# A change to a kernel

A Trainium2 kernel in raw Bass. Each change is traced through the code before it is run; then its result is given, and at the end why.

## The inputs

From the reference program:

~~~python
D_MODEL = 1024
BATCH = 1
SEQ = 1024
DEPTH = 1
DEC_BATCH = 1
DEC_SEQ = 32
PAST_LEN = 256
CHUNK = 64
N_HEADS_ATT = 16
HEAD_DIM = 64
ATT_WIDTH = N_HEADS_ATT * HEAD_DIM
ATT_SCALE = HEAD_DIM ** -0.5
Q_BLOCK = 128
SSM_EXPAND = 2
D_INNER = SSM_EXPAND * D_MODEL
SSM_HEAD_DIM = 64
N_HEADS_SSM = D_INNER // SSM_HEAD_DIM
N_GROUPS = 8
D_STATE = 128
CONV_W = 4
CONV_DIM = D_INNER + 2 * N_GROUPS * D_STATE
D_FF = 4 * D_MODEL
D_PROJ = 3 * ATT_WIDTH + N_HEADS_ATT + D_INNER + CONV_DIM + N_HEADS_SSM + 2 * D_MODEL
EPS = 1e-6
kernel_name = 'fox_ssd_hybrid_stream_step'
_drawn_inputs = setup_inputs
def setup_inputs(seed: int = 0) -> dict:
    key = jax.random.key(seed)
    ks = jax.random.split(key, 32)
    f32 = jnp.float32
    def nrm(k, shape, scale):
        return jax.random.normal(k, shape, f32) * scale
    dt0 = jnp.exp(jax.random.uniform(ks[16], (DEPTH, N_HEADS_SSM), f32, np.log(1e-3), np.log(1e-1)))
    return {
        'x_prompt': nrm(ks[0], (BATCH, SEQ, D_MODEL), 1.0),
        'x_sample': nrm(ks[1], (DEC_BATCH, DEC_SEQ, D_MODEL), 1.0),
        'cache_k': nrm(ks[2], (DEPTH, DEC_BATCH, PAST_LEN, N_HEADS_ATT, HEAD_DIM), 1.0),
        'cache_v': nrm(ks[3], (DEPTH, DEC_BATCH, PAST_LEN, N_HEADS_ATT, HEAD_DIM), 1.0),
        'cache_logf': jax.nn.log_sigmoid(3.0 + nrm(ks[4], (DEPTH, DEC_BATCH, PAST_LEN, N_HEADS_ATT), 0.5)),
        'state_conv': nrm(ks[5], (DEPTH, DEC_BATCH, CONV_W - 1, CONV_DIM), 1.0),
        'state_ssm': nrm(ks[6], (DEPTH, DEC_BATCH, N_HEADS_SSM, SSM_HEAD_DIM, D_STATE), 0.1),
        'norm1_w': 1.0 + nrm(ks[7], (DEPTH, D_MODEL), 0.02),
        'w_in': nrm(ks[8], (DEPTH, D_MODEL, D_PROJ), D_MODEL ** -0.5),
        'b_f': 3.0 + nrm(ks[9], (DEPTH, N_HEADS_ATT), 0.3),
        'q_norm_w': 1.0 + nrm(ks[10], (DEPTH, HEAD_DIM), 0.02),
        'k_norm_w': 1.0 + nrm(ks[11], (DEPTH, HEAD_DIM), 0.02),
        'conv_w': nrm(ks[12], (DEPTH, CONV_W, CONV_DIM), 0.5),
        'conv_b': nrm(ks[13], (DEPTH, CONV_DIM), 0.02),
        'dt_bias': dt0 + jnp.log(-jnp.expm1(-dt0)),
        'A_log': jnp.log(jax.random.uniform(ks[14], (DEPTH, N_HEADS_SSM), f32, 1.0, 16.0)),
        'D_skip': 1.0 + nrm(ks[15], (DEPTH, N_HEADS_SSM), 0.1),
        'ssm_norm_w': 1.0 + nrm(ks[17], (DEPTH, D_INNER), 0.02),
        'w_pa': nrm(ks[18], (DEPTH, ATT_WIDTH, D_MODEL), ATT_WIDTH ** -0.5),
        'w_pb': nrm(ks[19], (DEPTH, D_INNER, D_MODEL), D_INNER ** -0.5),
        'w_out': nrm(ks[20], (DEPTH, D_MODEL, D_MODEL), D_MODEL ** -0.5),
        'norm2_w': 1.0 + nrm(ks[21], (DEPTH, D_MODEL), 0.02),
        'w_up': nrm(ks[22], (DEPTH, D_MODEL, D_FF), D_MODEL ** -0.5),
        'w_down': nrm(ks[23], (DEPTH, D_FF, D_MODEL), D_FF ** -0.5),
    }
def setup_inputs(seed=0):
    import zlib
    import numpy as np
    out = dict(_drawn_inputs(seed))
    spreads = {}
    factors = {'cache_logf': 64.0,
     'q_norm_w': 25.447,
     'k_norm_w': 7.646,
     'ssm_norm_w': 5.325,
     'norm2_w': 3.241}
    for name, (base, spread) in spreads.items():
        noise = np.random.default_rng([zlib.crc32(name.encode()), seed]).standard_normal(out[name].shape)
        drawn = base * np.exp(spread * noise) if base else spread * noise
        out[name] = __import__('jax').numpy.asarray(drawn.astype(out[name].dtype))
    for name, factor in factors.items():
        out[name] = (out[name] * factor).astype(out[name].dtype)
    return out
~~~

## The kernel

This version passes the check below. Parts that the changes do not touch are left out, as marked.

~~~python
from contextlib import ExitStack
import numpy as np
import concourse.bass as bass
# ... lines 4 to 10 stand in the diff
P = 128
D = 1024
KB = D // P
TP = 1024
TS = 32
PAST = 256
T = TP + TS
NT = TP // P
TW = (NT + 1) * P
TT = T // 3
H = 16
HD = 64
DI = 2048
HS = 32
G = 8
N = 128
GH = HS // G
GW = DI // G
CW = 4
CD = DI + 2 * G * N
FF = 4 * D
KEYS = TP + PAST + TS
FS = 512
EPS = 1e-6
NEG = -1e30
C_Q, C_K, C_V, C_F = 0, D, 2 * D, 3 * D
C_Z = C_F + H
C_X = C_Z + DI
C_B = C_X + DI
C_C = C_B + G * N
C_DT = C_X + CD
C_GA = C_DT + HS
DPROJ = C_GA + 2 * D
PW = 256
class Chain:
    def __init__(self, eng, sem):
        self.eng, self.sem, self.base, self.n = eng, sem, 0, 0
    def __call__(self, ins):
        ins.then_inc(self.sem, 1)
        self.n += 1
        self.eng.wait_ge(self.sem, self.base + self.n)
    def enter(self, i, per):
        self.base, self.n, self.per = i * per, 0, per
    def leave(self):
        assert self.n == self.per, (self.n, self.per)
class Core:
    def __init__(self, nc, ctx):
# ... lines 58 to 65 stand in the diff
        self.wlo = [ctx.enter_context(nc.sbuf_tensor(f"w_lo{b}", [P, KB * PW], F32R)) for b in range(2)]
        self.passed = ctx.enter_context(nc.semaphore("passed"))
    def semaphores(self, ctx, tag):
        held = []
        def clear():
            self.nc.clear_and_free_semaphores(held)
            self.nc.all_engine_barrier()
        ctx.callback(clear)
        def new(name):
            held.append(self.nc.alloc_semaphore(f"{tag}_{name}"))
            return held[-1]
        return new
    def hold(self, eng, sem, value):
        eng.wait_ge(sem, value)
        eng.sem_inc(self.passed, 1)
def loop(eng, count, body):
    for i in range(count):
        body(i, i == count - 1)
def constants(core):
    nc = core.nc
    with ExitStack() as ctx:
        made = core.semaphores(ctx, "const")("made")
        block = ctx.enter_context(nc.Block())
        @block.gpsimd
# ... lines 90 to 105 stand in the diff
    with ExitStack() as ctx:
        sb = lambda n, s, dt=F32: ctx.enter_context(nc.sbuf_tensor(f"{tag}_{n}", s, dt))
        sem = core.semaphores(ctx, f"{tag}")
        rows = sb("rows", [P, NT + 1, D])
        junk = sb("junk", [P, D])
        ss = sb("ss", [P, NT + 1])
        wb = sb("wb", [P, D])
        loaded = [sem(f"loaded{t}") for t in range(NT + 1)]
        w_loaded, summed, rooted, scaled = sem("w_loaded"), sem("summed"), sem("rooted"), sem("scaled")
        turned, hi_made, lo_made, padded = sem("turned"), sem("hi_made"), sem("lo_made"), sem("padded")
        mean_made, inverted, p_loaded, p_split = sem("mean_made"), sem("inverted"), sem("panel_loaded"), sem("panel_split")
        block = ctx.enter_context(nc.Block())
        def half_tiles(t):
            n = rows_of(t)
            return [(2 * t + half, slice(4 * half, 4 * half + 4),
                     core.banks[:, (2 * t + half) % 4, 0:4 * n].rearrange("p (k n) -> p k n", k=4)) for half in range(2)]
        @block.sync
        def _(sp):
            sp.dma_start(rows[:, 0, :], srcs[0][0:P, :]).then_inc(loaded[0], 16)
            sp.dma_start(wb[:], norm_w.to_broadcast([P, D])).then_inc(w_loaded, 16)
            for t in range(1, NT):
                sp.dma_start(rows[:, t, :], srcs[0][t * P:(t + 1) * P, :]).then_inc(loaded[t], 16)
            sp.dma_start(rows[0:TS, NT, :], srcs[1]).then_inc(loaded[NT], 16)
            sp.dma_start(core.raw[:].rearrange("p (k m) -> p k m", k=KB), following.rearrange("(k p) m -> p k m", p=P)).then_inc(p_loaded, 16)
        @block.scalar
        def _(act):
            for t in range(NT + 1 + 2 * AHEAD):
                if t == NT + 1:
                    act.wait_ge(p_loaded, 16)
                    nc.scalar.activation(core.whi[0][:], core.raw[:], ACT.Copy).then_inc(p_split, 1)
                if t <= NT:
                    n = rows_of(t)
                    act.wait_ge(loaded[t], 16)
                    if t:
                        act.wait_ge(summed, t)
                    nc.scalar.activation(junk[0:n, :], rows[0:n, t, :], ACT.Square, accum_out=ss[0:n, t:t + 1]).then_inc(summed, 1)
                if 0 <= t - AHEAD <= NT:
                    r = t - AHEAD
                    n = rows_of(r)
                    act.wait_ge(mean_made, r + 1)
                    nc.scalar.activation(ss[0:n, r:r + 1], ss[0:n, r:r + 1], ACT.Sqrt).then_inc(rooted, 1)
                s = t - 2 * AHEAD
                if s >= 0:
                    for i, blocks, bank in half_tiles(s):
                        act.wait_ge(turned, i + 1)
                        nc.scalar.activation(hi[:, blocks, s * P:s * P + rows_of(s)], bank, ACT.Copy).then_inc(hi_made, 1)
        @block.vector
        def _(dve):
            nc.vector.memset(hi[:, :, T + TS:TW].bitcast(F32), 0.0).then_inc(padded, 1)
            def mean(t):
                n = rows_of(t)
                dve.wait_ge(summed, t + 1)
                nc.vector.tensor_scalar(ss[0:n, t:t + 1], ss[0:n, t:t + 1], 1.0 / D, EPS, ALU.mult, ALU.add).then_inc(mean_made, 1)
            def scale(t):
                n = rows_of(t)
                dve.wait_ge(rooted, t + 1)
                nc.vector.reciprocal(ss[0:n, t:t + 1], ss[0:n, t:t + 1]).then_inc(inverted, 1)
                dve.wait_ge(inverted, t + 1)
                nc.vector.scalar_tensor_tensor(out=rows[0:n, t, :], in0=rows[0:n, t, :], scalar=ss[0:n, t:t + 1], in1=wb[0:n, :],
                                               op0=ALU.mult, op1=ALU.mult).then_inc(scaled, 1)
            dve.wait_ge(w_loaded, 16)
            for t in range(NT + 1 + 2 * AHEAD):
                if t <= NT:
# ... lines 169 to 178 left out
            nc.vector.tensor_copy(hi[:, :, T:T + TS], lo[:, :, TP:T].bitcast(F32)).then_inc(padded, 1)
# ... lines 180 to 182 left out
        def _(pe):
            for t in range(NT + 1):
                n = rows_of(t)
                pe.wait_ge(scaled, t + 1)
                for half in range(2):
# ... lines 188 to 190 left out
                    for k in range(4):
                        kb = 4 * half + k
                        last = nc.tensor.transpose(core.banks[:, i % 4, k * n:(k + 1) * n],
                                                   rows[0:n, t, kb * P:(kb + 1) * P], core.ident[0:n, 0:n])
# ... lines 195 to 197 left out
        self.core, self.nc, self.rounds, self.banks = core, core.nc, rounds, banks
# ... lines 199 to 229 left out
        bank = self.core.banks[:, self.banks[n % len(self.banks)], 0:PW]
# ... lines 231 to 414 left out
class Decays:
# ... lines 416 to 419 left out
        self.core, self.nc, self.hi, self.lo = core, core.nc, hi, lo
# ... lines 421 to 424 left out
        self.v, self.e, self.u, self.c, self.both = (sb(f"dec_{n}", [R, T]) for n in ("v", "e", "u", "c", "both"))
# ... lines 426 to 435 left out
        self.at = {}
# ... lines 437 to 454 left out
    def dve(self, dve, n):
        nc, FR, DR, core = self.nc, self.FR, self.DR, self.core
        v, e, u, l, c, both, acum, at = self.v, self.e, self.u, self.l, self.c, self.both, self.acum, self.at
# ... lines 458 to 496 left out
        elif n == 15:
# ... lines 498 to 505 left out
            step(nc.vector.tensor_tensor(diag[DR, :, :], core.ident[DR, DR].rearrange("p (h o) -> p h o", o=1).to_broadcast([HS, HS, NT + 1]),
# ... lines 507 to 526 left out
        nc, at = self.nc, self.at
# ... lines 528 to 541 left out
        nc, DR, v, e, at = self.nc, self.DR, self.v, self.e, self.at
# ... lines 543 to 567 left out
    def pe(self, pe, n):
        nc, core, DR, R, at = self.nc, self.core, self.DR, self.R, self.at
# ... lines 570 to 576 left out
        elif n == 6:
            for t in range(2):
                ins = nc.tensor.transpose(core.banks[0:H, 4, t * P:(t + 1) * P], self.past[:, t, :], core.ident[:])
            ins.then_inc(self.turned, 1)
        elif self.TURNS <= n < self.TURNS + NT + 1:
# ... lines 582 to 584 left out
            for s, x in enumerate((self.both, self.acum)):
                ins = nc.tensor.transpose(core.banks[0:m, t % 2, s * P:s * P + R], x[:, t * P:t * P + m], core.ident[0:R, 0:R])
# ... lines 587 to 590 left out
def project_qkv(core, hi, lo, w_in, norm_weights, q_to, k_to, v_to, *decay_args):
    nc = core.nc
    with ExitStack() as ctx:
        sb = lambda n, s, dt=F32: ctx.enter_context(nc.sbuf_tensor(f"qkv_{n}", s, dt))
        sem = core.semaphores(ctx, "qkv")
# ... lines 596 to 604 left out
        block = ctx.enter_context(nc.Block())
# ... lines 606 to 645 left out
class SiluTm:
    RING = 2
    def __init__(self, sb, sem, per, to_prompt, to_running):
# ... lines 649 to 651 left out
        self.tanhed, self.made = sem("z_tanhed"), sem("z_made")
# ... lines 653 to 659 left out
    def act(self, act, i, n):
        s = self.stream
        for k, t in s.mine(self, n):
# ... lines 663 to 666 left out
            if u >= 2:
                act.wait_ge(self.made, u - 1)
            s.nc.scalar.activation(self.tanh[u % 2][0:m, :], s.bank(n, m, PW), ACT.Tanh, scale=0.5).then_inc(self.tanhed, 1)
            s.nc.scalar.activation(self.stage[u % self.RING][0:m, :], s.bank(n, m, PW), ACT.Copy).then_inc(s.free, 1)
    def dve(self, dve, i, n):
        s = self.stream
        for k, t in s.mine(self, n):
# ... lines 674 to 677 left out
            s.nc.vector.scalar_tensor_tensor(out=x, in0=self.tanh[u % 2][0:m, :], scalar=1.0, in1=x,
                                             op0=ALU.add, op1=ALU.mult).then_inc(self.made, 1)
    def store(self, sp, u):
# ... lines 681 to 683 left out
        sp.wait_ge(self.made, u + 1)
# ... lines 685 to 721 left out
class ConvFm:
# ... lines 723 to 726 left out
    def __init__(self, sb, sem, per, conv_w, conv_b, state, to, tail_prompt, tail_running):
# ... lines 728 to 736 left out
        self.tanhed, self.made = sem("co_tanhed"), sem("co_made")
# ... lines 738 to 749 left out
    def start_pe(self, pe, bank):
        pe.wait_ge(self.p_loaded, 48)
        for j in range(2):
            ins = self.stream.nc.tensor.transpose(bank[:, 256 + j * P:256 + (j + 1) * P], self.rows[j][:], self.stream.core.ident[:])
        ins.then_inc(self.p_turned, 1)
    def start_act(self, act, bank=None):
# ... lines 756 to 758 left out
        bank = self.bank
# ... lines 760 to 763 left out
    def start_dve(self, dve):
# ... lines 765 to 767 left out
        dve.sem_inc(self.made, 1)
        dve.wait_ge(self.cleared, 2)
        dve.wait_ge(self.p_made, 3)
    def act(self, act, i, n):
        s, NB = self.stream, self.NB
        copy = s.nc.scalar.activation
        for k, m in self.ended(n - 4):
            B = (i * self.per + k) * 2 + m
            act.wait_ge(self.chain, 4 * B + 12)
            act.wait_ge(self.made, B + 1)
# ... lines 778 to 795 left out
    def dve(self, dve, i, n):
# ... lines 797 to 815 left out
        for k, m in self.ended(n - 5):
            B = (i * self.per + k) * 2 + m
            dve.wait_ge(self.tanhed, B + 1)
            s.nc.vector.scalar_tensor_tensor(out=self.co[m][:], in0=self.tanh[:], scalar=1.0, in1=self.co[m][:],
                                             op0=ALU.add, op1=ALU.mult).then_inc(self.made, 1)
    def sp(self, sp, i, n):
        for k, m in self.ended(n - 5):
            B = (i * self.per + k) * 2 + m
            self.stream.core.hold(sp, self.made, B + 2)
# ... lines 825 to 827 left out
    def finish_pe(self, pe, bank):
# ... lines 829 to 832 left out
        for st in range(2):
            ins = s.nc.tensor.transpose(bank[0:rows, 256 + st * P:256 + (st + 1) * P], self.tails[:, st, :, :].rearrange("p j m -> p (j m)"), s.core.ident[:])
# ... lines 835 to 934 left out
class Handover:
    ROWS, YR = 3, 3
    def __init__(self, core, ctx, gate_d, y_d, att_d, norm_w, state_to):
        self.core, self.nc = core, core.nc
        sb = lambda n, s, dt=F32: ctx.enter_context(core.nc.sbuf_tensor(f"hand_{n}", s, dt, side="right"))
        sem = core.semaphores(ctx, "hand")
# ... lines 941 to 965 left out
def branches(core, handed, rms, gates, w_pa, w_pb, merged, following):
    nc = core.nc
    ST = NT + 1
    with ExitStack() as ctx:
        sb = lambda n, s, dt=F32: ctx.enter_context(nc.sbuf_tensor(f"br_{n}", s, dt))
        sem = core.semaphores(ctx, "br")
# ... lines 972 to 980 left out
        block = ctx.enter_context(nc.Block())
# ... lines 982 to 1016 left out
        def _(pe):
            def turn(u):
# ... lines 1019 to 1023 left out
                for i, blocks, _, _ in halves(u):
                    if i >= 4:
                        core.hold(pe, t_lo, i - 3)
                    for k in range(4):
                        kb = blocks.start + k
                        ins = nc.tensor.transpose(core.banks[:, 4 + i % 4, k * n:(k + 1) * n], rows[u % 3][0:n, kb * P:(kb + 1) * P], core.ident[0:n, 0:n])
# ... lines 1030 to 1089 left out
def out_norm(core, merged, w_out, x_srcs, x2_to, norm2_w, hi, lo, following):
    nc = core.nc
    ST = NT + 1
    with ExitStack() as ctx:
        sb = lambda n, s, dt=F32: ctx.enter_context(nc.sbuf_tensor(f"out_{n}", s, dt))
        sem = core.semaphores(ctx, "out")
# ... lines 1096 to 1102 left out
        padded, meaned, rooted, inverted = sem("padded"), sem("meaned"), sem("rooted"), sem("inverted")
        m_hi, m_lo = sem("merged_hi"), sem("merged_lo")
        block = ctx.enter_context(nc.Block())
# ... lines 1106 to 1124 left out
        def _(pe):
            for n in range(END):
                if n < ST:
                    pe.wait_ge(m_lo, min(((n + 1) * P - 1) // TT, 2) + 1)
                if n == ST - 1:
                    pe.wait_ge(padded, 2)
# ... lines 1131 to 1137 left out
                for i, blocks, _, _ in halves(t):
                    if i >= 4:
                        core.hold(pe, t_lo, i - 3)
                    for k in range(4):
                        kb = blocks.start + k
                        ins = nc.tensor.transpose(core.banks[:, 4 + i % 4, k * m:(k + 1) * m], rows[t % 3][0:m, kb * P:(kb + 1) * P], core.ident[0:m, 0:m])
# ... lines 1144 to 1162 left out
        def _(dve):
# ... lines 1164 to 1168 left out
            nc.vector.memset(hi[:, :, T + TS:TW].bitcast(F32), 0.0).then_inc(padded, 1)
            dve.wait_ge(m_lo, 3)
            nc.vector.tensor_copy(hi[:, :, T:T + TS], lo[:, :, TP:T].bitcast(F32)).then_inc(padded, 1)
# ... lines 1172 to 1199 left out
def mlp(core, hi, lo, acc, w_up, w_down, x2_prompt, x2_running, y_prompt, y_running):
# ... lines 1201 to 1207 left out
    with ExitStack() as ctx:
        sb = lambda n, s, dt=F32: ctx.enter_context(nc.sbuf_tensor(f"mlp_{n}", s, dt))
        sem = core.semaphores(ctx, f"mlp")
# ... lines 1211 to 1231 left out
        block = ctx.enter_context(nc.Block())
# ... lines 1233 to 1359 left out
        def _(pe):
            pe.sem_inc(full, 1)
            def turn(i):
# ... lines 1363 to 1370 left out
                for k in range(4):
                    ins = nc.tensor.transpose(core.banks[0:rows_of(t), NB + i % 2, k * P:(k + 1) * P],
                                              acc[:, 4 * half + k, t * P:t * P + rows_of(t)], core.ident[:])
                ins.then_inc(turned, 1)
            def body(s, last):
                for j in range(4):
                    b = j % 2
                    pe.wait_ge(lo_made[b], 2 * s + j // 2 + 1)
                    kb, width = (KB, PW) if j < 2 else (FB, 512)
                    xh, xl = (hi, lo) if j < 2 else (uhi, ulo)
                    wh, wl = (w[b][:].rearrange("p (k m) -> p k m", k=kb) for w in (whi, wlo))
                    for t in range(UP if j < 2 else DOWN):
                        n = start_of[j] + t
                        m, r = down_tile(j, t, last) if j >= 2 else (t // 3, t % 3)
                        if j == 2 and t < 3:
                            pe.wait_ge(u_made, s * 2 * UP + 2 * UP + r)
                        pe.wait_ge(free, s * PER + n + 1)
                        passes = [(x, w, k) for k in range(kb) for x, w in ((xh, wh), (xh, wl), (xl, wh))]
                        for c, (x, w, k) in enumerate(passes):
                            ins = nc.tensor.matmul(core.banks[:, n % NB, 0:TT], w[:, k, m * P:(m + 1) * P], x[:, k, r * TT:(r + 1) * TT],
                                                   start=c == 0, stop=c == len(passes) - 1)
                        ins.then_inc(full, 1)
                        if last and j == 3:
                            for i in turns_at[t]:
                                turn(i)
            loop(pe, SLICES, body)
            for i in TAIL:
                turn(i)
def attention_z_xbc(core, hi, lo, w_in, z_d, xbc_d, conv, q_d, k_prompt, k_running, v_prompt, v_running, cache_k, cache_v,
                    aug_q, aug_k, att_d):
    nc = core.nc
    AUG = 4
    KX = HD + AUG
    ST = NT + 1
    HR = 4
    ROUNDS = H // HR
    E = H * ST
    SAMPLE = PAST + TS
    SCALE = HD ** -0.5
    nkeys = [P * (s + 1) for s in range(NT)] + [SAMPLE]
    blocks = [[(j * P, min(P, n - j * P)) for j in range((n + P - 1) // P)] for n in nkeys]
    groups = [[b[g:g + 4] for g in range(0, len(b), 4)] for b in blocks]
    first_group = [sum(len(g) for g in groups[:s]) for s in range(ST + 1)]
    NG = first_group[ST]
    K0, QA, K1, QB, KS = range(5)
    PREP = 5
    prep_step = {3: K0, 4: QA, 7: K1, 8: QB, 0: KS}
    B_SCORES, B_TURNED, B_PREP, B_OUT, B_TILES = 0, 2, 4, 5, (6, 7)
    with ExitStack() as ctx:
        sb = lambda n, s, dt=F32: ctx.enter_context(nc.sbuf_tensor(f"att_{n}", s, dt))
        sem = core.semaphores(ctx, f"att")
        two = lambda n, s, dt=F32: [sb(f"{n}{b}", s, dt) for b in range(2)]
        XP, ZP = CD // PW // ROUNDS, DI // PW // ROUNDS
        xbc = ConvFm(sb, sem, XP, *conv["params"], xbc_d, *conv["tails"])
        z = SiluTm(sb, sem, ZP, z_d[0:TP, :], z_d[TP:T, :])
        x_panel = lambda k: (False, lambda i: w_in[:, bass.ds((i * XP + k) * PW + C_X, PW)], xbc, k)
        z_panel = lambda k: (True, lambda i: w_in[:, bass.ds((i * ZP + k) * PW + C_Z, PW)], z, k)
        stream = Stream(core, "tiles", sb, sem, hi, lo, [x_panel(0), x_panel(1), z_panel(0), x_panel(2), x_panel(3), z_panel(1)],
                        ROUNDS, B_TILES, w_in[:, C_GA:C_GA + PW])
        xbc.stream = z.stream = stream
        out_bank = core.banks[:, B_OUT, :]
        xbc.bank = out_bank
        OR = 4
        q, k, v = sb("q", [P, NT + 1, HD]), sb("k", [P, NT + 3, HD]), sb("v", [P, NT + 3, HD])
        v_hl = two("v_hl", [P, NT + 3, 2 * HD], F32R)
        Qa, Qb = [two(n, [P, w], F32R) for n, w in (("qa", 512), ("qb", 512 + P))]
# ... lines 1437 to 1442 stand in the diff
        q_loaded, k_loaded, v_loaded = sem("q_loaded"), sem("k_loaded"), sem("v_loaded")
# ... lines 1444 to 1450 stand in the diff
        t_full, t_hi, t_lo = sem("probs_turned"), sem("probs_hi"), sem("probs_lo")
        pv, inverted, o_low_made, o_made = sem("pv_done"), sem("inverted"), sem("o_low_made"), sem("o_made")
        block = ctx.enter_context(nc.Block())
        order = [(h, s) for h in range(H) for s in range(ST)]
        total = ROUNDS * stream.slots
        every = total // (total - E)
        steps = [None if n % every == every - 1 else order[n - n // every] for n in range(total)]
        assert [x for x in steps if x] == order
        tile = lambda n: (n // stream.slots, n % stream.slots, n // stream.slots == ROUNDS - 1)
        def after(h, s):
            return (h, s + 1) if s + 1 < ST else (h + 1, 0)
        def q_tile(s):
            pair, c = (Qa, s * P) if s < 4 else (Qb, (s - 4) * P)
            return [x[:, c:c + P] for x in pair]
        def k_chunks(h, s):
            if s == NT:
                return [(Kcs, SAMPLE)]
            n = nkeys[s]
            return [(Kc0[h % 2], min(n, 512))] + ([(Kc1, n - 512)] if n > 512 else [])
        def prepared(s):
            return {0: K0, 4: K1}.get(s), {0: QA, 4: QB}.get(s)
        SEQ = [K0, QA, K1, QB, KS]
        def prep_no(h, g):
            return h * PREP + g
        def prep_tiles(g):
            if g == K0 or g == K1:
                return [(k[:, t, :], P, (t % 4) * P) for t in (range(4) if g == K0 else range(4, 8))]
            if g == QA or g == QB:
                return [(q[:, t, :], P, (t % 4) * P) for t in (range(4) if g == QA else range(4, 8))]
            return [(k[:, NT + t, :], P, t * P) for t in range(2)] + [(k[0:TS, NT + 2, :], TS, PAST), (q[0:TS, NT, :], TS, SAMPLE)]
        def prep_steps(h, s):
            if s not in prep_step:
                return []
            g = prep_step[s]
            hn = h if g == KS else h + 1
            return [(hn, g)] if hn < H else []
        @block.sync
        def _(sp):
            def load(h):
                cols = slice(h * HD, (h + 1) * HD)
                if h:
                    sp.wait_ge(prep_full, prep_no(h, 0))
                sp.dma_start(k[:, 0:NT, :], k_prompt[:, cols].rearrange("(t p) d -> p t d", p=P)).then_inc(k_loaded, 16)
                sp.dma_start(k[:, NT:NT + 2, :], cache_k[:, cols].rearrange("(t p) d -> p t d", p=P)).then_inc(k_loaded, 16)
                sp.dma_start(k[0:TS, NT + 2, :], k_running[:, cols]).then_inc(k_loaded, 16)
                sp.dma_start(q[:, 0:NT, :], q_d[0:TP, cols].rearrange("(t p) d -> p t d", p=P)).then_inc(q_loaded, 16)
                sp.dma_start(q[0:TS, NT, :], q_d[TP:T, cols]).then_inc(q_loaded, 16)
                if h:
                    sp.wait_ge(v_lo_made, 2 * h)
                sp.dma_start(v[:, 0:NT, :], v_prompt[:, cols].rearrange("(t p) d -> p t d", p=P)).then_inc(v_loaded, 16)
                sp.dma_start(v[:, NT:NT + 2, :], cache_v[:, cols].rearrange("(t p) d -> p t d", p=P)).then_inc(v_loaded, 16)
                sp.dma_start(v[0:TS, NT + 2, :], v_running[:, cols]).then_inc(v_loaded, 16)
            def load_bias(h, g):
                used = {K0: (h - 2, NT - 1), QA: (h - 1, 3), K1: (h - 1, NT - 1), QB: (h - 1, NT), KS: (h - 1, NT)}[g]
                if used[0] >= 0:
                    sp.wait_ge(s_full, used[0] * ST + used[1] + 1)
                rows = slice(HD, KX)
                if g == K0:
                    sp.dma_start(Kc0[h % 2][1][rows, :].bitcast(F32), aug_k[h, :, 0:512]).then_inc(aug_loaded[g], 16)
                elif g == QA:
                    sp.dma_start(Qa[1][rows, :].bitcast(F32), aug_q[h, :, 0:512]).then_inc(aug_loaded[g], 16)
                elif g == K1:
                    sp.dma_start(Kc1[1][rows, :].bitcast(F32), aug_k[h, :, 512:TP]).then_inc(aug_loaded[g], 16)
                elif g == QB:
                    if h == 0:
                        sp.wait_ge(padded, 2)
                    sp.dma_start(Qb[1][rows, 0:512].bitcast(F32), aug_q[h, :, 512:TP]).then_inc(aug_loaded[g], 16)
                    sp.dma_start(Qb[1][rows, 512:512 + TS].bitcast(F32), aug_q[h, :, TP + PAST:KEYS]).then_inc(aug_sample, 16)
                else:
                    sp.dma_start(Kcs[1][rows, :].bitcast(F32), aug_k[h, :, TP:KEYS]).then_inc(aug_loaded[g], 16)
            def store(e):
                h, s = order[e]
                cols = slice(h * HD, (h + 1) * HD)
                sp.wait_ge(o_made, e + 1)
                sp.dma_start(att_d[s * P:s * P + rows_of(s), cols], o[e % OR][0:rows_of(s), :]).then_inc(o_stored[e % OR], 16)
            load(0)
            for g in SEQ:
                load_bias(0, g)
            stream.start_sp(sp)
            bias_at = {1: K0, 4: QA, 7: K1, 8: QB, 0: KS}
            for n in range(total):
                if steps[n]:
                    h, s = steps[n]
                    if s == 1 and h + 1 < H:
                        load(h + 1)
                    if s in bias_at:
                        g = bias_at[s]
                        hn = h if g == KS else h + 1
                        if 0 < hn < H:
                            load_bias(hn, g)
                i, j, last = tile(n)
                stream.sp(sp, i, j, last)
                if steps[n] and h * ST + s:
                    store(h * ST + s - 1)
            store(E - 1)
            for j in range(OR):
                sp.wait_ge(o_stored[j], 16 * (E // OR))
            z.finish(sp)
            xbc.finish(sp)
        @block.tensor
        def _(pe):
            def prep(h, g):
                if g == K0:
                    pe.wait_ge(k_loaded, 48 * (h + 1))
                elif g == QA:
                    pe.wait_ge(q_loaded, 32 * (h + 1))
                if prep_no(h, g):
                    pe.wait_ge(prep_lo, prep_no(h, g))
                for src, n, col in prep_tiles(g):
                    ins = nc.tensor.transpose(core.banks[0:HD, B_PREP, col:col + n], src, core.ident[0:n, 0:n])
# ... lines 1561 to 1566 stand in the diff
                    pe.wait_ge(aug_loaded[K0], 16 * (h + 1))
                    pe.wait_ge(aug_loaded[QA], 16 * (h + 1))
                elif s == 4:
                    pe.wait_ge(prep_lo, prep_no(h, KS) + 1)
                    pe.wait_ge(doubled, prep_no(h, KS) + 1)
                    pe.wait_ge(aug_loaded[K1], 16 * (h + 1))
                    pe.wait_ge(aug_loaded[QB], 16 * (h + 1))
                elif s == NT:
                    pe.wait_ge(aug_loaded[KS], 16 * (h + 1))
                    pe.wait_ge(aug_sample, 16 * (h + 1))
                if e:
                    pe.wait_ge(s_exp, e)
                q1, q2 = q_tile(s)
                chunks = k_chunks(h, s)
                for c, ((k1, k2), w) in enumerate(chunks):
                    bank = core.banks[:, B_SCORES + c, 0:w]
# ... lines 1583 to 1589 stand in the diff
                e, m = h * ST + s, rows_of(s)
                if g == 0:
                    pe.wait_ge(s_exp, e + 1)
                bank = core.banks[:, B_TURNED + (h * NG + first_group[s] + g) % 2, :]
                for j, (off, w) in enumerate(groups[s][g]):
                    ins = nc.tensor.transpose(bank[0:w, j * P:j * P + m], pr[e % 2][0:m, off:off + w], core.ident[0:m, 0:m])
                ins.then_inc(t_full, 1)
            def product(h, s, g):
                e, n = h * ST + s, h * NG + first_group[s] + g
                if s == 0:
                    pe.wait_ge(v_lo_made, 2 * h + 2)
                if g == 0 and e >= 2:
                    pe.wait_ge(o_made, e - 1)
                pe.wait_ge(t_lo, n + 1)
                out = out_bank[:, (e % 2) * P:(e % 2) * P + P]
                for j, (off, w) in enumerate(groups[s][g]):
                    vt = v_hl[h % 2][0:w, off // P + (NT if s == NT else 0), :]
                    first, end = off == 0, off + w == nkeys[s]
                    cols = slice(j * P, (j + 1) * P)
                    p_hi, p_lo = pT_hi[n % 2][0:w, cols], pT_lo[n % 2][0:w, cols]
                    if first:
                        nc.tensor.matmul(out, p_hi, vt, start=True, stop=False)
                        wide = P if end else HD
                        ins = nc.tensor.matmul(out[:, 0:wide], p_lo, vt[:, 0:wide], start=False, stop=end)
                    else:
                        nc.tensor.matmul(out[:, 0:HD], p_lo, vt[:, 0:HD], start=False, stop=False)
                        ins = nc.tensor.matmul(out, p_hi, vt, start=False, stop=end)
                if end:
                    ins.then_inc(pv, 1)
            xbc.start_pe(pe, out_bank)
            pe.wait_ge(padded, 2)
            for g in SEQ[:2]:
                prep(0, g)
            scores(0, 0)
            for g in SEQ[2:4]:
                prep(0, g)
            for n in range(total):
                i, j, _ = tile(n)
                if steps[n] is None:
                    stream.pe(pe, i, j)
                    continue
                h, s = steps[n]
                for g in range(len(groups[s])):
                    turn(h, s, g)
                hn, sn = after(h, s)
                if hn < H:
                    scores(hn, sn)
                stream.pe(pe, i, j)
                for hp, g in prep_steps(h, s):
                    prep(hp, g)
                for g in range(len(groups[s])):
                    product(h, s, g)
            pe.wait_ge(o_made, E)
            xbc.finish_pe(pe, out_bank)
        @block.scalar
        def _(act):
            def make_hi(h, g):
                act.wait_ge(prep_full, prep_no(h, g) + 1)
                bank = core.banks[0:HD, B_PREP, :]
                if g == K0 or g == K1:
                    dst = (Kc0[h % 2] if g == K0 else Kc1)[0]
                    nc.scalar.activation(dst[0:HD, :], bank, ACT.Copy).then_inc(prep_hi, 1)
                elif g == QA or g == QB:
                    dst = (Qa if g == QA else Qb)[1]
                    nc.scalar.activation(dst[0:HD, 0:512], bank, ACT.Copy, scale=SCALE).then_inc(prep_hi, 1)
                else:
                    nc.scalar.activation(Kcs[0][0:HD, :], bank[:, 0:SAMPLE], ACT.Copy).then_inc(prep_hi, 1)
                    nc.scalar.activation(Qb[1][0:HD, 512:512 + TS], bank[:, SAMPLE:SAMPLE + TS], ACT.Copy, scale=SCALE).then_inc(prep_hi, 1)
            def exp(h, s):
                e, m, n = h * ST + s, rows_of(s), nkeys[s]
                act.wait_ge(s_max, e + 1)
                if e >= 2:
                    act.wait_ge(pv, e - 1)
                    act.wait_ge(inverted, e - 1)
                scored = core.banks[0:m, B_SCORES:B_SCORES + 2, :].rearrange("p a n -> p (a n)")[:, 0:n]
                nc.scalar.activation(pr[e % 2][0:m, 0:n], scored, ACT.Exp, bias=nmax[e % 2][0:m, :], accum_out=rsum[e % 2][0:m, :]).then_inc(s_exp, 1)
            def probs_hi(h, s):
                m = rows_of(s)
                for g in range(len(groups[s])):
                    n, parts = h * NG + first_group[s] + g, len(groups[s][g])
                    act.wait_ge(t_full, n + 1)
                    view = lambda x: x.rearrange("p (j m) -> p j m", m=P)[:, 0:parts, 0:m]
                    nc.scalar.activation(view(pT_hi[n % 2][:]), view(core.banks[:, B_TURNED + n % 2, :]), ACT.Copy).then_inc(t_hi, 1)
            def split_v(h):
                act.wait_ge(v_loaded, 48 * (h + 1))
                for rows, t in ((slice(0, P), slice(0, NT + 2)), (slice(0, TS), slice(NT + 2, NT + 3))):
                    nc.scalar.activation(v_hl[h % 2][rows, t, 0:HD], v[rows, t, :], ACT.Copy).then_inc(v_hi_made, 1)
            stream.start_act(act)
            for g in SEQ[:2]:
                make_hi(0, g)
            exp(0, 0)
            split_v(0)
            for g in SEQ[2:4]:
                make_hi(0, g)
            for n in range(total):
                if steps[n]:
                    h, s = steps[n]
                    probs_hi(h, s)
                    hn, sn = after(h, s)
                    if hn < H:
                        exp(hn, sn)
                    if s == 5 and h + 1 < H:
                        split_v(h + 1)
                i, j, last = tile(n)
                stream.act(act, i, j, last)
                if steps[n]:
                    for hp, g in prep_steps(h, s):
                        make_hi(hp, g)
            xbc.finish_act(act, out_bank)
        @block.gpsimd
        def _(pool):
            def double(h, g):
                pool.wait_ge(prep_hi, 6 * h + (6 if g in (QB, KS) else g + 1))
                if g == QA or g == QB:
                    pair, cols = (Qa, slice(0, 512)) if g == QA else (Qb, slice(0, 512 + TS))
                    nc.gpsimd.tensor_copy(pair[0][0:HD, cols], pair[1][0:HD, cols].bitcast(F32)).then_inc(doubled, 1)
# ... lines 1706 to 1711 stand in the diff
        @block.vector
        def _(dve):
            for x in Qb:
                nc.vector.memset(x[:, 512:512 + P].bitcast(F32), 0.0).then_inc(padded, 1)
            def make_lo(h, g):
                bank = core.banks[:, B_PREP, :]
                low = slice(HD, P)
                if g == K0 or g == K1:
                    x, y = Kc0[h % 2] if g == K0 else Kc1
                    dve.wait_ge(prep_hi, 6 * h + g + 1)
                    nc.vector.tensor_tensor(y[0:HD, :], bank[0:HD, :], x[0:HD, :].bitcast(F32), ALU.subtract).then_inc(prep_lo, 1)
                elif g == QA or g == QB:
                    x, y = Qa if g == QA else Qb
                    dve.wait_ge(prep_hi, 6 * h + g + 1)
                    nc.vector.scalar_tensor_tensor(out=x[low, 0:512], in0=bank[0:HD, :], scalar=SCALE, in1=y[0:HD, 0:512].bitcast(F32),
                                                   op0=ALU.mult, op1=ALU.subtract).then_inc(prep_lo, 1)
                else:
                    dve.wait_ge(prep_hi, 6 * h + 6)
                    cols = slice(512, 512 + TS)
                    nc.vector.scalar_tensor_tensor(out=Qb[0][low, cols], in0=bank[0:HD, SAMPLE:SAMPLE + TS], scalar=SCALE,
                                                   in1=Qb[1][0:HD, cols].bitcast(F32), op0=ALU.mult, op1=ALU.subtract)
                    nc.vector.tensor_tensor(Kcs[1][0:HD, :], bank[0:HD, 0:SAMPLE], Kcs[0][0:HD, :].bitcast(F32), ALU.subtract).then_inc(prep_lo, 1)
            def top_score(h, s):
                e, m, n = h * ST + s, rows_of(s), nkeys[s]
                dve.wait_ge(s_full, e + 1)
                scored = core.banks[0:m, B_SCORES:B_SCORES + 2, :].rearrange("p a n -> p (a n)")[:, 0:n]
                nc.vector.tensor_reduce(nmax[e % 2][0:m, :], scored, AX.X, ALU.max, negate=True).then_inc(s_max, 1)
            def probs_lo(h, s):
                m = rows_of(s)
                for g in range(len(groups[s])):
                    n, parts = h * NG + first_group[s] + g, len(groups[s][g])
                    dve.wait_ge(t_hi, n + 1)
                    view = lambda x: x.rearrange("p (j m) -> p j m", m=P)[:, 0:parts, 0:m]
                    nc.vector.tensor_tensor(view(pT_lo[n % 2][:]), view(core.banks[:, B_TURNED + n % 2, :]),
                                            view(pT_hi[n % 2][:]).bitcast(F32), ALU.subtract).then_inc(t_lo, 1)
            def split_v(h):
                for x, (rows, t) in enumerate(((slice(0, P), slice(0, NT + 2)), (slice(0, TS), slice(NT + 2, NT + 3)))):
                    dve.wait_ge(v_hi_made, 2 * h + x + 1)
                    nc.vector.tensor_tensor(v_hl[h % 2][rows, t, HD:2 * HD], v[rows, t, :], v_hl[h % 2][rows, t, 0:HD].bitcast(F32),
                                            ALU.subtract).then_inc(v_lo_made, 1)
            def scale(h, s):
                e, m = h * ST + s, rows_of(s)
                out = out_bank[0:m, (e % 2) * P:(e % 2) * P + P]
                r = rinv[e % 2][0:m, :]
                dve.wait_ge(s_exp, e + 1)
                nc.vector.reciprocal(r, rsum[e % 2][0:m, :]).then_inc(inverted, 1)
                dve.wait_ge(inverted, e + 1)
                dve.wait_ge(pv, e + 1)
                if e >= OR:
                    dve.wait_ge(o_stored[e % OR], 16 * (e // OR))
                y = o[e % OR][0:m, :]
                nc.vector.tensor_scalar(y, out[:, HD:2 * HD], r, None, ALU.mult).then_inc(o_low_made, 1)
                dve.wait_ge(o_low_made, e + 1)
                nc.vector.scalar_tensor_tensor(out=y, in0=out[:, 0:HD], scalar=r, in1=y, op0=ALU.mult, op1=ALU.add).then_inc(o_made, 1)
            stream.start_dve(dve)
            for g in SEQ[:2]:
                make_lo(0, g)
            top_score(0, 0)
            split_v(0)
            for g in SEQ[2:4]:
                make_lo(0, g)
            for n in range(total):
# ... lines 1774 to 1787 left out
def ssd_gates(core, hi, lo, w_in, following, handed, xbc_d, z_d, acum_d, state_in, d_skip, rms, keep):
# ... lines 1789 to 1792 left out
    with ExitStack() as ctx:
        sb = lambda n, s, dt=F32: ctx.enter_context(nc.sbuf_tensor(f"ssd_{n}", s, dt))
        sem = core.semaphores(ctx, f"ssd")
        two = lambda n, s: [sb(f"{n}{b}", s) for b in range(2)]
# ... lines 1797 to 1839 left out
        block = ctx.enter_context(nc.Block())
# ... lines 1841 to 1911 left out
        def _(pe):
            def turn(e):
# ... lines 1914 to 1919 left out
                for m in range(3):
                    nc.tensor.transpose(core.banks[0:n, B_TURN, m * P:(m + 1) * P], x[:, m, 0:n], core.ident[:])
                nc.tensor.matmul(core.banks[0:n, B_TURN, 3 * P:3 * P + n], x[:, 2, 0:n], x[:, 3, 0:n], start=True, stop=True).then_inc(turned, 1)
            def turn_in(g):
# ... lines 1924 to 1926 left out
                for m in range(2):
                    ins = nc.tensor.transpose(state_bank(0, m, m + 1), st_in[g % 2][:, m, :], core.ident[:])
                ins.then_inc(in_turned, 1)
            def turn_out(g):
                pe.wait_ge(h_made, (g + 1) * NC)
                pe.wait_ge(in_copied, min(g + 2, G))
                for s, h in enumerate((h_prompt, h_running)):
                    for m in range(2):
                        ins = nc.tensor.transpose(state_bank(s, m, m + 1), h[g % 2][:, m * P:(m + 1) * P], core.ident[:])
# ... lines 1936 to 2058 left out
        def _(dve):
# ... lines 2060 to 2067 left out
            def seg(e):
# ... lines 2069 to 2072 left out
                for k in range(GH):
                    ins = nc.vector.scalar_tensor_tensor(out=L[par][0:n, k, 0:n], in0=ab[e % 3][0:n, k, 0:n],
                                                         scalar=acum_tm[0:n, c, g * GH + k:g * GH + k + 1],
                                                         in1=core.maskT[0:n, 0:n], op0=ALU.subtract, op1=ALU.add)
# ... lines 2077 to 2146 left out
def hybrid_layer(nc, I, O):
# ... lines 2148 to 2162 left out
    with ExitStack() as ctx:
        core = Core(nc, ctx)
        constants(core)
        rms = ctx.enter_context(nc.sbuf_tensor("rms", [P, NT + 1, G], F32))
        hand_ctx = ctx.enter_context(ExitStack())
        with ExitStack() as keep_ctx:
            keep = [keep_ctx.enter_context(nc.sbuf_tensor(f"keep_{n}", s, F32)) for n, s in
                    (("dt", [P, NT + 1, HS]), ("acum", [P, NT + 1, HS]), ("w", [P, NT + 1, HS]), ("ea", [P, NT + 1, HS]), ("cdec", [P, HS, NT + 1]))]
            with ExitStack() as x_ctx:
                hi = x_ctx.enter_context(nc.sbuf_tensor("xn_hi", [P, KB, TW], F32R))
                lo = x_ctx.enter_context(nc.sbuf_tensor("xn_lo", [P, KB, TW], F32R))
# ... lines 2174 to 2186 left out
        merged = ctx.enter_context(nc.sbuf_tensor("merged", [P, KB, T], F32))
        branches(core, handed, rms, (ga_d, gs_d), I["w_pa"][0], I["w_pb"][0], merged, I["w_out"][0][:, 0:PW])
        hand_ctx.close()
        hi = ctx.enter_context(nc.sbuf_tensor("h_hi", [P, KB, TW], F32R))
        lo = ctx.enter_context(nc.sbuf_tensor("h_lo", [P, KB, TW], F32R))
# ... lines 2192 to 2207 left out
    I = {n: nc.dram_tensor(f"in_{n}", arrays[f"in_{n}"].shape, F32, kind="ExternalInput").ap() for n in _INS}
# ... lines 2209 to 2212 left out
~~~

## The check

Each version is built for the chip and then run in the instruction-level simulator with its race detector on. The run must end, and the outputs must be finite and agree with the reference within bounds. A version can fail by a data race, a semaphore race, a deadlock, NaN or inf, wrong values, a read of memory that it has not written, or a refusal by the build. The simulator fills memory that was never written with NaN and refuses most reads of bytes that still belong to an earlier tile.

## Change 1, to the kernel above

~~~diff
--- before.py
+++ after.py
@@ -4,7 +4,6 @@
 from concourse import mybir
 F32 = mybir.dt.float32
 F32R = mybir.dt.float32r
-BF16 = mybir.dt.bfloat16
 ALU = mybir.AluOpType
 ACT = mybir.ActivationFunctionType
 AX = mybir.AxisListType
@@ -58,8 +57,6 @@
         self.nc, self.ctx = nc, ctx
         self.banks = ctx.enter_context(nc.psum_tensor("banks", [P, 8, 512], F32))
         self.ident = ctx.enter_context(nc.sbuf_tensor("ident", [P, P], F32))
-        self.identb = ctx.enter_context(nc.sbuf_tensor("identb", [P, P], BF16))
-        self.maskb = ctx.enter_context(nc.sbuf_tensor("maskb", [P, P], BF16))
         self.maskT = ctx.enter_context(nc.sbuf_tensor("maskT", [P, P], F32))
         self.raw = ctx.enter_context(nc.sbuf_tensor("w_raw", [P, KB * PW], F32))
         self.whi = [ctx.enter_context(nc.sbuf_tensor(f"w_hi{b}", [P, KB * PW], F32R)) for b in range(2)]
@@ -90,16 +87,12 @@
         def _(pool):
             nc.gpsimd.memset(core.ident[:], 0.0).then_inc(made, 1)
             nc.gpsimd.memset(core.maskT[:], 0.0).then_inc(made, 1)
-            nc.gpsimd.memset(core.maskb[:], 0.0).then_inc(made, 1)
-            pool.wait_ge(made, 3)
+            pool.wait_ge(made, 2)
             nc.gpsimd.affine_select(out=core.ident[:], in_=core.ident[:], compare_op=ALU.not_equal, fill=1.0,
                                     base=0, pattern=[[-1, P]], channel_multiplier=1).then_inc(made, 1)
             nc.gpsimd.affine_select(out=core.maskT[:], in_=core.maskT[:], compare_op=ALU.is_ge, fill=NEG,
                                     base=0, pattern=[[1, P]], channel_multiplier=-1).then_inc(made, 1)
-            nc.gpsimd.affine_select(out=core.maskb[:], in_=core.maskb[:], compare_op=ALU.is_ge, fill=NEG,
-                                    base=0, pattern=[[-1, P]], channel_multiplier=1).then_inc(made, 1)
-            pool.wait_ge(made, 6)
-            nc.gpsimd.tensor_copy(core.identb[:], core.ident[:]).then_inc(made, 1)
+            pool.wait_ge(made, 4)
 def norm_split(core, tag, srcs, hi, lo, norm_w, following):
     nc = core.nc
     AHEAD = 2
@@ -1437,6 +1430,7 @@
         Kc0 = [two(f"k0{b}", [P, 512], F32R) for b in range(2)]
         Kc1, Kcs = two("k1", [P, 512], F32R), two("ks", [P, SAMPLE], F32R)
         pr = two("pr", [P, TP])
+        identr, maskr = sb("identr", [P, P], F32R), sb("maskr", [P, P], F32R)
         pT_hi, pT_lo = two("pT_hi", [P, 512], F32R), two("pT_lo", [P, 512], F32R)
         o = [sb(f"o{j}", [P, HD]) for j in range(OR)]
         nmax, rsum, rinv = two("nmax", [P, 1]), two("rsum", [P, 1]), two("rinv", [P, 1])
@@ -1444,7 +1438,7 @@
         aug_loaded = [sem(f"aug_loaded{g}") for g in range(PREP)]
         aug_sample = sem("aug_sample")
         o_stored = [sem(f"o_stored{j}") for j in range(OR)]
-        padded = sem("padded")
+        padded, masked = sem("padded"), sem("masked")
         prep_full, prep_hi, prep_lo, doubled = sem("prep_full"), sem("prep_hi"), sem("prep_lo"), sem("doubled")
         v_hi_made, v_lo_made = sem("v_hi_made"), sem("v_lo_made")
         s_full, s_max, s_exp = sem("scores_full"), sem("max_made"), sem("exp_made")
@@ -1561,6 +1555,8 @@
                 ins.then_inc(prep_full, 1)
             def scores(h, s):
                 e, m = h * ST + s, rows_of(s)
+                if e == 0:
+                    pe.wait_ge(masked, 2)
                 if s == 0:
                     pe.wait_ge(prep_lo, prep_no(h, QA) + 1)
                     pe.wait_ge(doubled, prep_no(h, QA) + 1)
@@ -1583,7 +1579,7 @@
                     end = c == len(chunks) - 1
                     nc.tensor.matmul(bank, q1, k1[:, 0:w], start=True, stop=False)
                     if end:
-                        nc.tensor.matmul(bank[0:m, w - m:w], core.identb[0:m, 0:m], core.maskb[0:m, 0:m], start=False, stop=False)
+                        nc.tensor.matmul(bank[:, w - m:w], maskr[0:m, :], identr[0:m, 0:m], start=False, stop=False)
                     ins = nc.tensor.matmul(bank, q2[0:KX, :], k2[0:KX, 0:w], start=False, stop=True)
                 ins.then_inc(s_full, 1)
             def turn(h, s, g):
@@ -1706,6 +1702,9 @@
                 else:
                     x = (Kc0[h % 2] if g == K0 else Kc1 if g == K1 else Kcs)[0]
                     nc.gpsimd.tensor_copy(x[HD:P, :], x[0:HD, :].bitcast(F32)).then_inc(doubled, 1)
+            nc.gpsimd.tensor_copy(identr[:], core.ident[:]).then_inc(masked, 1)
+            nc.gpsimd.tensor_copy(maskr[:], core.maskT[:]).then_inc(masked, 1)
+            pool.wait_ge(masked, 2)
             for h in range(H):
                 for g in SEQ:
                     double(h, g)
~~~

### Trace

1. The hunks, in order.
- Import: `BF16` is dropped.
- `Core`: `identb` and `maskb` (bf16, [128,128]) are dropped.
- `constants`: the memset and select of `maskb` and the copy to `identb` go; the waits on `made` become 2 and 4.
- Attention buffers: new `identr`, `maskr`, [128,128] F32R.
- New semaphore `masked`.
- `scores`: `pe.wait_ge(masked, 2)` at `e == 0`.
- `scores`: the mask matmul becomes `bank[:, w - m:w]`, lhsT `maskr[0:m, :]`, rhs `identr[0:m, 0:m]`, banks 0 and 1.
- GpSimd block: two copies into `identr` and `maskr`, then `pool.wait_ge(masked, 2)`.

2. Removed names. `BF16` served only the two removed tensors in the printed lines. Outside `constants`, `core.identb` and `core.maskb` were read only by the replaced matmul; the SSD code reads `core.maskT`, the transposes read `core.ident`, and both remain.

3. `made`. Two memsets raise it to 2, matching `pool.wait_ge(made, 2)`. Two selects raise it to 4, matching `pool.wait_ge(made, 4)`. The removed `wait_ge(made, 6)` guarded the removed copy; its replacement makes GpSimd wait for both selects before the block ends. `clear` then runs `clear_and_free_semaphores` and `all_engine_barrier`, so `ident` and `maskT` are complete before any later phase reads them.

4. `masked`. Can different increments meet a wait? Only two increments exist, both attached to the copies, and both waits ask for 2, the full count. The copies wait on nothing, and they stand before the `double` loop, so the PE wait cannot close a cycle: PE runs `xbc.start_pe`, `wait_ge(padded, 2)`, `prep(0, K0)`, `prep(0, QA)`, then `scores(0, 0)` with e = 0. GpSimd reaches `double(0, K0)` after its own wait on 2, which its own copies satisfy. The semaphore comes from `sem`, so the same callback clears it at exit.

5. Writers of the new bytes. `tensor_copy(identr[:], core.ident[:])` and `tensor_copy(maskr[:], core.maskT[:])` cover all 128 partitions by 128 columns under the new names. The only reader is the mask matmul, first issued in `scores(0, 0)` behind `pe.wait_ge(masked, 2)`. Later calls follow on the same PE stream, after that wait has passed, and nothing rewrites the two tensors. Neighbours on GpSimd: the two copies touch disjoint destinations, and `double` touches the Q and K tiles only. All operands are SBUF, as GpSimd requires. The form, F32 source into an F32R destination on GpSimd, is that of `tensor_copy(x[HD:P, :], x[0:HD, :].bitcast(F32))` two lines above, and it is an engine copy, not a DMA cast.

6. Mask orientation. The Trainium skill, "TensorE: Matmul & The Clock Gate", states that a matmul gives the transpose of the stationary operand times the moving one. Old: out[q, j] = maskb[q, j], where the select keeps 0 for q − j ≥ 0 (`pattern=[[-1, P]], channel_multiplier=1`) and fills NEG for j > q. New: out[q, j] = Σₖ maskr[k, q]·identr[k, j] = maskT[j, q] for j < m. `maskT` has `pattern=[[1, P]], channel_multiplier=-1`: element [p, f] is 0 for f − p ≥ 0. With p = j, f = q, it is 0 for q ≥ j and NEG for q < j. Test: q = 0, j = 1 gives NEG; q = 1, j = 0 gives 0. The two masks are the same.

7. Shapes by trip. s = 0: m = 128, chunk w = 128, columns 0:128 of bank 0, lhsT [128,128], rhs [128,128], out [128,128]. s = 3: w = 512, columns 384:512 of bank 0. s = 4: nkeys 640, chunks 512 and 128, mask on bank 1 columns 0:128. s = 7: bank 1, w = 512, columns 384:512. s = 8: m = 32 (the running rows, `TS`), w = 288, columns 256:288 of bank 0, lhsT `maskr[0:32, :]` is K = 32, M = 128, rhs [32,32], out [128,32]. Contraction, output partitions and columns agree in each case; all operands start at partition 0.

8. The wider output at s = 8. Are partitions 32 to 127 now written where nothing was before? The group's first matmul, `matmul(bank, q1, k1[:, 0:w], start=True)`, writes all 128 partitions with `q1` = `Qb[0][:, 512:640]`. The Trainium skill, "PSUM — Partial Sum Buffer", states that this clears the bits of the bank's written quadrants and sets them on its columns, so the mask matmul accumulates on all four quadrants. For q ≥ 32 and j < 32, maskT[j, q] = 0, so zero is added. `top_score` and `exp` read `[0:m]` only. The bank is free by `pe.wait_ge(s_exp, e)`, which already covered 128-partition writes by the first matmul.

9. Row tiles. The same page warns that writes from different row tiles of one tiling mode into one bank collide. At s = 8 the three matmuls have K = 128, 32 and 68, every operand starting at partition 0, so every tile position is row 0; no second row tile is involved.

10. Values. F32R may round its contents; the Trainium skill does not say how. Entries are 0, 1 and about −1e30. Products are 0·x = 0 or NEG·1, all finite, and each output gets a single nonzero term. A rounded −1e30 still dwarfs the scores: `cache_logf` ×64 summed over 256 steps is of order 1e3, and q·k with the enlarged norm weights stays far below 1e30. The diagonal is unmasked, so each row maximum is finite, and exp of about −1e30 gives 0, as under the bf16 value.

11. Operand legality. Both operands are F32R in SBUF, output fp32 in PSUM, 128 output partitions, the same dtype as the neighbours `q1`, `k1`. Column counts 128 and 32 are even, and the offsets 0, 256 and 384 are multiples of 8 bytes. An F32R matmul with under 128 rows and an offset output range already appears in `product` (`p_hi` is `[0:w, cols]` with w = 32, `out` at `(e % 2) * P`), and step 7 shows the shapes are consistent in themselves.

12. Space. Added 2 × 512 = 1024 bytes per partition in the attention phase, removed 2 × 256 = 512: net +512 bytes there, −512 elsewhere. The `Stream`, `ConvFm` and `SiluTm` allocations are left out, so the total cannot be formed.

13. Weighing. No printed line gives a race, an ambiguous wait, a cycle or a changed mask. The riskiest new access is the PE's read of `maskr` and `identr` in `scores(0, 0)`, closed by `pe.wait_ge(masked, 2)` against the two GpSimd copies. The residual risk is a build refusal, from the extra 512 bytes of SBUF or a rule on the F32R mask matmul, neither shown by the code. The forecast is a pass.

Verdict before the run: it passes the check (chance of passing: 88 in 100).

### Result

The version passed the check. It also gave the right result on a Trainium2 chip.

## Why change 1 passed

A near version failed with a data race:

~~~text
RaceCondition: Serialization hazard (Pool instruction with Q7 core 4 writing SBUF partitions 64-79 then Pool instruction with Q7 core 0 writing SBUF partitions 64-79): the earlier instruction is Pool instruction #11 and engine Pool is only synchronized with Pool instructions through #9 when the current instruction issues; two Q7 cores both reading, or both writing, the same 16 SBUF partitions at the same time can corrupt data and hang the Pool engine (seen on trn2 hardware). Make the Pool engine wait for the earlier instruction's completion before it issues the current one.
Earlier instruction:
[cut]
~~~

From that version to this one:

~~~diff
--- before.py
+++ after.py
@@ -5,5 +5,4 @@
 F32 = mybir.dt.float32
 F32R = mybir.dt.float32r
-BF16 = mybir.dt.bfloat16
 ALU = mybir.AluOpType
 ACT = mybir.ActivationFunctionType
@@ -1706,4 +1705,5 @@
             nc.gpsimd.tensor_copy(identr[:], core.ident[:]).then_inc(masked, 1)
             nc.gpsimd.tensor_copy(maskr[:], core.maskT[:]).then_inc(masked, 1)
+            pool.wait_ge(masked, 2)
             for h in range(H):
                 for g in SEQ:
~~~

The most fragile place is inside the GpSimd stream, between the two new copies and the first `double`. The rule comes from the message: two Q7 cores both reading, or both writing, the same 16 SBUF partitions at once is a hazard, whatever the tensors. In a Pool compute instruction the cores are counted from the operand's start partition.

`tensor_copy(maskr[:], core.maskT[:])` starts at partition 0, so core 4 writes partitions 64-79. `double(0, K0)` issues `tensor_copy(x[HD:P, :], ...)`, whose output starts at 64, so core 0 writes partitions 64-79. That is the pair of cores in the message; the earlier instruction, #11, is likely the `maskr` copy, with Pool synchronized only through #9.

The near version had only `pool.wait_ge(prep_hi, 1)` between them. `prep_hi` follows the loads, `prep(0, K0)` and `make_hi`, none of which waits on `masked`. The added `pool.wait_ge(masked, 2)` holds Pool until both copies complete. The Trainium skill, "GPSIMD Engine Reference", states that consecutive Pool instructions are no barrier between the cores. In the kernel before the change no Pool instruction preceded `double` in that block.

The mask values hold because `maskr` as the stationary operand is transposed by the matmul, giving NEG for keys after the query.

The trace in hindsight. Steps 4 to 8 decided the pass, but the tightest risk was missed. Step 4 checked `pool.wait_ge(masked, 2)` only for its count and for deadlock. Step 5 closed the GpSimd neighbours on disjoint tensors, which does not protect them; the hazard goes by partitions, and that wait closes it.

Step 11 is false in "the offsets 0, 256 and 384": the offsets w − m are 0, 128, 256 and 384 (s = 1 has w = 256, m = 128). Step 10 is false in "each output gets a single nonzero term": a masked output gets one and an unmasked output gets none.

Step 2 took unprinted lines to hold no `BF16` or `identb`; step 12 rested on left-out allocations. The result settles both, and the F32R mask matmul, which built and ran right on the chip.

To carry over. Disjoint tensors do not clear it where two Pool operands, both read or both written, start on different partitions, since different Q7 cores can then serve the same 16 partitions.
